# A change to a kernel

A Trainium2 kernel in raw Bass. Each change is traced through the code before it is run; then its result is given, and at the end why.

## The inputs

From the reference program:

~~~python
D_MODEL = 1024
BATCH = 1
SEQ = 256
DEPTH = 4
N_MIXERS = 3
N_A = (DEPTH + 2) // 3
N_B = (DEPTH + 1) // 3
N_C = DEPTH // 3
BLOCK = 128
N_META = 16
PAD = BLOCK - N_META
NEG = -1e30
DEEPNORM_ALPHA = (2.0 * DEPTH) ** 0.25
DEEPNORM_BETA = (8.0 * DEPTH) ** -0.25
LN_EPS = 1e-5
RMS_EPS = 1e-6
FOX_HEADS = 16
FOX_HEAD_DIM = 64
FOX_GATE_BIAS = 4.0
SWA_Q_HEADS = 16
SWA_KV_HEADS = 2
SWA_HEAD_DIM = 64
WINDOW = 128
ROPE_THETA = 500000.0
ROPE_DIM = SWA_HEAD_DIM // 4
MLA_HEADS = 16
MLA_Q_LORA = 384
MLA_KV_LORA = 256
MLA_NOPE = 64
MLA_ROPE = 32
MLA_V = 64
MLA_ROPE_THETA = 10000.0
D_FF = 2816
CONV_W = 3
kernel_name = "hybrid_fox_swa_mla_convffn_trunk"
~~~

The reference program's inputs, by name, type and shape:

~~~text
x: float32 [1, 256, 1024]
meta_tokens: float32 [16, 1024]
ln1_g: float32 [4, 1024]
ln1_b: float32 [4, 1024]
ln2_g: float32 [4, 1024]
ln2_b: float32 [4, 1024]
fox_w_in: float32 [2, 1024, 3088]
fox_b_f: float32 [2, 16]
fox_w_o: float32 [2, 1024, 1024]
swa_w_in: float32 [1, 1024, 1280]
swa_sinks: float32 [1, 16]
swa_w_o: float32 [1, 1024, 1024]
mla_w_a: float32 [1, 1024, 672]
mla_g_q: float32 [1, 384]
mla_g_kv: float32 [1, 256]
mla_w_uq: float32 [1, 384, 1536]
mla_w_ukv: float32 [1, 256, 2048]
mla_w_o: float32 [1, 1024, 1024]
ffn_w_in: float32 [4, 1024, 5632]
ffn_conv_w: float32 [4, 3, 5632]
ffn_conv_b: float32 [4, 5632]
ffn_w_out: float32 [4, 2816, 1024]
~~~

## The kernel

This version passes the check below. Parts that the changes do not touch are left out, as marked.

~~~python
from contextlib import ExitStack
import numpy as np
import concourse.bass as bass
from concourse import mybir
F32 = mybir.dt.float32
F32R = mybir.dt.float32r
ALU = mybir.AluOpType
ACT = mybir.ActivationFunctionType
P = 128
D = 1024
DC = D // P
SEQ = 256
N_META = 16
T = SEQ + N_META
# ... lines 15 to 19 left out
HEADS = 16
HD = 64
ROPE_DIM = HD // 4
WINDOW = 128
Q_LORA, KV_LORA, MLA_ROPE = 384, 256, 32
# ... lines 25 to 38 left out
PAIRS = HEADS // 2
ROPED0 = 1 + PAIRS + 1
CHUNKS = ((0, N_META), (N_META, N_META + P), (N_META + P, T))
SCOL = (0, 16, 160, 432)
SW = SCOL[3]
PCOL = (0, P, 3 * P)
# ... lines 45 to 57 left out
        before = {u for p in self.panels[:j] for u, _, _ in p}
# ... lines 59 to 62 left out
ROPE_PANELS = 4
def rope_head(name):
    return Stage(name, [[(0, r * QT + k, k) for k in range(QT)] for r in range(2)], 1, banks=2)
def latent_pairs(name):
    sizes = [QT] * (ROPE_PANELS - 2) + [QT, KT] * PAIRS
# ... lines 68 to 74 left out
MIXER = {
    "fox": [whole("v", 8, 4), whole("qk", 16, banks=2), whole("o", 8, 4)],
    "swa": [whole("vk", 2), whole("q", 8, banks=2), whole("o", 8, 4, shift=2)],
# ... lines 78 to 83 left out
    for kind in KINDS:
# ... lines 85 to 92 left out
NEXT = [s for a, kind in enumerate(KINDS) for s in
# ... lines 94 to 96 left out
TABLES = "natural_log_exp_and_others"
ROPES = [sum({"fox": 0, "swa": 1 + 8, "mla": 1 + 4}[k] for k in KINDS[:a + 1]) for a in range(DEPTH)]
def const_columns():
    at, n = {}, 0
    for name, width in (
        ("ident", P), ("ones", P), ("perm_swa", P), ("perm_mla", P),
        ("mask_causal", SW), ("mask_window", SW),
        ("cos_swa", T), ("sin_swa", T), ("cos_mla", T), ("sin_mla", T),
        ("ln", DEPTH * 2 * 2 * DC), ("conv", DEPTH * 2 * FC * 4), ("sinks", HEADS),
        ("gate_b", 2), ("gate_w", 2 * DC * 16), ("rms_g", 5), ("pick", HEADS),
# ... lines 107 to 110 left out
CONST, N_CONST = const_columns()
INITS = 8
def build_program(nc, x, weights, consts, out):
    with ExitStack() as ctx:
        def sb(name, shape, dt=F32):
            return ctx.enter_context(nc.sbuf_tensor(name, shape, dt))
        def sem(name):
            return ctx.enter_context(nc.semaphore(name))
        h_all = sb("h", [P, DC + 2, T])
        h, squares = h_all[:, 0:DC], h_all[:, DC:DC + 2]
# ... lines 121 to 124 left out
        with nc.sbuf_tensor("keys", [P, HEADS, T], F32) as keys:
            pass
        hid2 = sb("hid2", [P, 2, FC - FA, ROW], F32R)[:, :, :, 0:T]
        queries = sb("queries", [P, HEADS, T])
# ... lines 129 to 134 left out
        pick = sb("pick", [P, HEADS], F32R)
# ... lines 136 to 138 left out
        scores = sb("scores", [P, 2, SW])
# ... lines 140 to 142 left out
        neg_sinks = sb("neg_sinks", [P, HEADS])
# ... lines 144 to 147 left out
        totals = sb("totals", [P, 2, T])
        rstd = sb("rstd", [P, T])
        eps = sb("eps", [P, 4])
        lat_col = sb("lat_col", [P, 2, 3])
        q_scale = sb("q_scale", [P, 3])
        ps = ctx.enter_context(nc.psum_tensor("ps", [P, 8, 512], F32))
# ... lines 154 to 157 left out
        ident, ones = c("ident"), c("ones")
# ... lines 159 to 162 left out
        raw_landed = [sem(f"raw_landed{s}") for s in range(RING)]
        x_landed = [sem(f"x_landed{n}") for n in range(X_PARTS)]
        const_landed, out_stored = sem("const_landed"), sem("out_stored")
        hi_ready, lo_ready, w_used = sem("hi_ready"), sem("lo_ready"), sem("w_used")
        panel_done, bank_free = sem("panel_done"), sem("bank_free")
        init_done = sem("init_done")
        mean_done, mean_squared, mean_copied = sem("mean_done"), sem("mean_squared"), sem("mean_copied")
        sq_mean_done, var_done, std_done = sem("sq_mean_done"), sem("var_done"), sem("std_done")
        sums_added, centered = sem("sums_added"), sem("centered")
        squared, rescaled, norm_hi = sem("squared"), sem("rescaled"), sem("norm_hi")
        affine_done, h_ready, out_ready = sem("affine_done"), sem("h_ready"), sem("out_ready")
        taken, scored, masked = sem("taken"), sem("scored"), sem("masked")
        exped, normed, transposed = sem("exped"), sem("normed"), sem("transposed")
        pt_copied, mixed = sem("pt_copied"), sem("mixed")
        o_hi, o_split = sem("o_hi"), sem("o_split")
        v_turned, v_copied = sem("v_turned"), sem("v_copied")
        gate_hi_done, gate_split = sem("gate_hi_done"), sem("gate_split")
        gate_done, gate_act, decay_done = sem("gate_done"), sem("gate_act"), sem("decay_done")
        swapped, roped, rope_key = sem("swapped"), sem("roped"), sem("rope_key")
        key_roped = sem("key_roped")
# ... lines 183 to 188 stand in the diff
        class Own:
            def __init__(self, eng, s):
                self.eng, self.s, self.base, self.k = eng, s, 0, 0
                self.i, self.per, self.looping = 0, 0, False
            def turn(self, i, per, first=0):
                if not self.looping:
                    self.base += self.k
                self.i, self.per, self.k, self.looping = i, per, 0, True
                self.off = self.base - first * per
            def turned(self, turns):
                assert self.k == self.per, (self.k, self.per)
                self.base += turns * self.per
                self.k, self.looping = 0, False
            def mark(self, ins):
                ins.then_inc(self.s, 1)
                self.k += 1
                return self.i * self.per + (self.off + self.k) if self.looping else self.base + self.k
            def link(self, ins):
                self.eng.wait_ge(self.s, self.mark(ins))
        def bank(p, n=BANKS):
            return ps[:, p % n, 0:T]
# ... lines 210 to 227 left out
        def _(sp):
            sp.dma_start(raw[0][:], weights[0]).then_inc(raw_landed[0], 16)
            for n in range(X_PARTS):
                part = slice(n * DC // X_PARTS, (n + 1) * DC // X_PARTS)
# ... lines 232 to 250 left out
        def _(pe):
            def panel(s, u0, p0, i, j, rhs, ready, t0, freed=None, k0=0):
# ... lines 253 to 260 left out
                for n, (u, t, k) in enumerate(tiles):
# ... lines 262 to 279 left out
            def leading_panels(s, u0, p0, rhs, ready, count, t0, ks=range(DC)):
                for k in ks:
# ... lines 282 to 297 left out
            def leading_from_h(n, s, u0, p0, count, t0):
                slots = [(u0 + j) % RING for j in range(count)]
                banks = [bank(p0 + j + s.shift)[:, t0:T] for j in range(count)]
                for k in range(DC - 1):
                    at_k = slice(k * P, (k + 1) * P)
                    pe.wait_ge(norm_hi, 8 * n + k + 1)
                    for j, (b, slot) in enumerate(zip(banks, slots)):
# ... lines 305 to 315 left out
                at_k = slice((DC - 1) * P, DC * P)
                pe.wait_ge(h_ready, 8 * n + DC)
                for j, (b, slot) in enumerate(zip(banks, slots)):
# ... lines 319 to 357 left out
            def turn_value(m, where):
                b = ps[:, where]
                for ch in (2, 0, 1):
                    a, e = ch * P, min(T, (ch + 1) * P)
                    t = pe.transpose(b[0:e - a, ch * P:(ch + 1) * P], v_t(m)[:, a:e], ident)
                t.then_inc(v_turned, 1)
            def score(a, kind, hn):
                h0, s = HEADS * a, hn % 2
                q, key = queries[0:K_ROWS[kind], hn], keys[0:K_ROWS[kind], hn]
                if hn >= 2:
                    pe.wait_ge(masked, h0 + hn - 1)
                for ch, (lo, hi) in enumerate(CHUNKS):
                    m = pe.matmul(ps[0:hi - lo, 2 + s, SCOL[ch]:SCOL[ch + 1]], q[:, lo:hi], key[:, 0:hi],
                                  start=True, stop=True)
                m.then_inc(scored, 1)
            def score_pair(a, kind, m):
                if m:
                    pe.wait_ge(masked, HEADS * a + 2 * m)
                fox = kind == "fox"
                if fox:
                    for s in range(2):
                        hn = 2 * m + s
                        r = slice(HD * s, HD * s + HD)
                        pe.matmul(ps[:, 2 + s, 0:SW], pick[r, hn:hn + 1].broadcast_to([HD, P]),
                                  dec[r], start=True, stop=False)
                for ch, (lo, hi) in enumerate(CHUNKS):
                    hi_q = max(hi, P)
                    for s in range(2):
                        r = HD * s
                        ins = pe.matmul(ps[0:hi_q - lo, 2 + s, SCOL[ch]:SCOL[ch + 1]],
                                        queries[r:r + HD, m, lo:hi_q], keys[r:r + HD, m if fox else m // 4, 0:hi],
                                        start=not fox, stop=not fox or ch == 2)
                ins.then_inc(scored, 2)
            def turn(a, hn):
                h0 = HEADS * a
# ... lines 393 to 395 left out
                b, pr = ps[:, 4 + hn % 2], probs[:, hn % 4]
                def one(col, ch, key, keys_n=P):
                    q = P
                    c0 = PCOL[ch] + key
                    return pe.transpose(b[0:keys_n, col:col + q], pr[0:q, c0:c0 + keys_n], ident[0:q, 0:q])
# ... lines 401 to 406 left out
            def mix(a, kind, m):
                pe.wait_ge(pt_copied, HEADS * a + 2 * m + 2)
                pe.wait_ge(o_split, PAIRS * a + m)
                for n, (t, lo, c0) in enumerate(((0, 0, 0), (1, P, PT1), (2, 2 * P, PT2))):
                    for s in range(2):
                        hn = 2 * m + s
                        col = (hn // 8 if kind == "swa" else hn) * HD
                        ins = pe.matmul(ps[HD * s:HD * s + HD, 6, lo:T], v_tok[:, t, col:col + HD],
                                        probs_t[:, s, c0:c0 + T - lo], start=n == 0, stop=n == 2)
                ins.then_inc(mixed, 1)
            def output(n, stage, rhs, ready=None, after=None, lead=0, led=0):
# ... lines 418 to 420 left out
                pe.matmul(ps[:, 5, 0:T], ones, totals[:, 0, :], start=True, stop=False)
                pe.matmul(ps[:, 6, 0:T], ones, totals[:, 1, :], start=True, stop=False)
                pe.wait_ge(bank_free, p0 + 8)
                pe.matmul(ps[:, 5, 0:T], ones, h[:, 7, :], start=False, stop=True).then_inc(mean_done, 1)
                pe.wait_ge(squared, 8 * n + 8)
                pe.matmul(ps[:, 6, 0:T], ones, squares[:, 1, :], start=False, stop=True).then_inc(sq_mean_done, 1)
                if n < 2 * DEPTH - 1:
                    slot = LAYERS[(n + 1) // 2][NEXT[n]][1] % RING
                    pe.wait_ge(hi_ready, LAYERS[(n + 1) // 2][NEXT[n]][1] + 1)
                    with pe.Fori(0, WARM // 4):
                        for _ in range(4):
                            pe.matmul(ps[:, 7, 0:T], w_hi[slot][:, 0:P], w_hi[slot][:, P:P + T], start=True, stop=True)
            def third_panel(a, ks):
# ... lines 434 to 436 left out
                pe.wait_ge(masked, HEADS * (a + 1))
                pe.wait_ge(lo_ready, u0 + O_LEAD + 1)
                for k in ks:
# ... lines 440 to 444 left out
            def o_ready(a, kind, k):
                if k == 0:
                    pe.wait_ge(bank_free, LAYERS[a]["o"][2])
                if k == O_LED and kind != "mla":
                    turn(a, HEADS - 2)
                    turn(a, HEADS - 1)
# ... lines 451 to 456 left out
            def lead_o(a, kind, ks):
                s, u0, p0 = LAYERS[a]["o"]
                t0 = LAST_FROM["o"] if a == DEPTH - 1 else 0
                leading_panels(s, u0, p0, from_first, lambda k: o_ready(a, kind, k), O_LEAD, t0, ks)
            n_swap = [0]
            n_fox = 0
            for a, kind in enumerate(KINDS):
                nr = norm_ready(2 * a)
                if kind == "fox":
# ... lines 466 to 471 left out
                    def after_v(i, j):
# ... lines 473 to 477 left out
                        if m == 2:
                            pe.wait_ge(gate_split, 1)
                            for k in range(DC):
                                ghi, glo = (g[:, n_fox, k, :] for g in gate_parts)
                                out_ = ps[0:16, 6, 0:T]
# ... lines 483 to 519 left out
                elif kind == "swa":
                    perm = c("perm_swa")
                    gemm(a, "vk", from_h, nr, lead=2)
                    sq, uq, pq = LAYERS[a]["q"]
                    pv = LAYERS[a]["vk"][2]
                    first_swap = n_swap[0]
                    def swap(src, done, where=7):
                        pe.wait_ge(bank_free, done)
                        if n_swap[0] >= first_swap + 2:
                            pe.wait_ge(roped, n_swap[0])
                        pe.matmul(ps[:, where, 0:T], perm, src, start=True, stop=True).then_inc(swapped, 1)
                        n_swap[0] += 1
                    base = n_swap[0] + 1
                    for m in range(PAIRS + 2):
                        if m >= 2:
                            pe.wait_ge(roped, base + m - 1)
# ... lines 536 to 541 left out
                        if 1 <= m <= PAIRS:
                            swap(queries[:, m - 1, :], pq + m)
# ... lines 544 to 555 left out
                else:
                    perm = c("perm_mla")
                    pa = LAYERS[a]["a"][2]
                    sr, ur, pr = LAYERS[a]["r"]
                    _, uv, _ = LAYERS[a]["vt"]
                    sq, uq, pq = LAYERS[a]["qk"]
                    def sum_squares(ks):
# ... lines 563 to 570 stand in the diff
                            for k in ks:
                                ins = pe.matmul(ps[0:hi - lo, 5 if is_q else 4, n:n + 1], y[:, k % 4, lo:hi],
                                                ones[:, 0:1], start=k == ks[0], stop=k == ks[-1])
                        ins.then_inc(lat_sum, len(ks))
                    def swap(src):
                        pe.wait_ge(roped, n_swap[0])
                        pe.matmul(ps[:, 7, 0:T], perm, src, start=True, stop=True).then_inc(swapped, 1)
# ... lines 578 to 586 left out
                    def value_panel(n):
                        chunk, half = n // 2, n % 2
                        lo, hi = chunk * P, min(T, (chunk + 1) * P)
                        if n >= 2:
                            pe.wait_ge(vt_copied, n - 1)
                        out_ = ps[0:hi - lo, 2 + n % 2]
                        for k in range(KT):
# ... lines 594 to 597 left out
                            xhi, xlo = (x[:, LAT + QT + k, lo:hi] for x in (hid_hi, hid_lo))
# ... lines 599 to 603 left out
                            if n == 5 and k == 0:
                                m.then_inc(w_used, 1)
                        m.then_inc(vt_done, 1)
                    base = n_swap[0]
                    gemm(a, "a", from_h, nr, after=after_a, lead=3)
                    pe.wait_ge(bank_free, pa + 4)
                    panel(sr, ur, pr, 0, 0, from_latent(0), None, 0)
# ... lines 611 to 616 stand in the diff
                            swap_rope(n // 4)
                    for r in range(2):
                        panel(sq, uq, pq, 0, r, from_latent(0), None, 0)
                    for m in range(PAIRS + 1):
# ... lines 621 to 630 stand in the diff
                            score(a, kind, 2 * m - 1)
                        if m < PAIRS:
                            panel(sq, uq, pq, 0, 2 + 2 * m, from_latent(0), None, 0)
                            panel(sq, uq, pq, 0, 3 + 2 * m, from_latent(QT), None, 0)
                        else:
                            lead_o(a, kind, range(0, 5))
                            mix(a, kind, m - 3)
# ... lines 638 to 645 left out
                    turn(a, HEADS - 2)
                    turn(a, HEADS - 1)
                    mix(a, kind, PAIRS - 2)
                def after_o(i, j):
                    if i * 4 + j == O_LEAD - 1:
                        pe.wait_ge(masked, HEADS * (a + 1))
# ... lines 652 to 655 left out
        def _(act):
            own = Own(act, act_own)
            def split_hi(u):
# ... lines 659 to 662 left out
                act.activation(w_hi[slot][:], raw[slot][:], ACT.Copy).then_inc(hi_ready, 1)
# ... lines 664 to 672 left out
            def gemm(layer, name, evac=None, links=0, straight=False):
                s, _, p0 = LAYERS[layer][name]
                def turn(i):
                    own.turn(i, links)
# ... lines 677 to 686 left out
                own.turned(s.turns)
            n_v = [0]
            def copy_value(m, where):
                act.wait_ge(v_turned, n_v[0] + m + 1)
                b = ps[:, where]
                act.activation(v_tok[0:16, 2, m * P:(m + 1) * P], b[0:16, 2 * P:3 * P], ACT.Copy)
                act.activation(v_tok[:, 0:2, m * P:(m + 1) * P],
                               b[:, 0:2 * P].rearrange("p (c n) -> p c n", c=2), ACT.Copy).then_inc(v_copied, 1)
            def exps(a, kind, hn):
                h0, s = HEADS * a, hn % 2
                act.wait_ge(masked, h0 + hn + 1)
# ... lines 698 to 702 left out
                for ch, (lo, hi) in enumerate(CHUNKS):
                    r = hi - lo
                    ins = act.activation(probs[0:r, hn % 4, PCOL[ch]:PCOL[ch] + hi],
                                         scores[0:r, s, SCOL[ch]:SCOL[ch + 1]], ACT.Exp, scale=-1.0,
                                         bias=stats[0:r, s, 0, ch:ch + 1],
                                         accum_out=stats[0:r, s, 1, ch:ch + 1])
                ins.then_inc(exped, 1)
            def copy_turned(a, hn):
                s = hn % 2
                act.wait_ge(transposed, HEADS * a + hn + 1)
                if hn >= 2:
                    act.wait_ge(mixed, PAIRS * a + hn // 2)
                act.activation(probs_t[:, s, 0:PT2], ps[:, 4 + s, 0:PT2], ACT.Copy)
                act.activation(probs_t[0:TAIL, s, PT2:PTW], ps[0:TAIL, 4 + s, PT2:PTW],
                               ACT.Copy).then_inc(pt_copied, 1)
            def out_hi(a, m):
                act.wait_ge(mixed, PAIRS * a + m + 1)
                act.activation(hid_hi[:, m, :], ps[:, 6, 0:T], ACT.Copy).then_inc(o_hi, 1)
# ... lines 721 to 723 left out
            def square(n, k):
                p0 = LAYERS[n // 2]["down" if n % 2 else "o"][2]
                act.wait_ge(bank_free, p0 + k + 1)
                if k >= 2:
                    act.wait_ge(sums_added, 6 * n + max(1, k - 2))
                elif n and k == 1:
                    act.wait_ge(sq_mean_done, n)
                act.activation(squares[:, k % 2, :], h[:, k, :], ACT.Square).then_inc(squared, 1)
# ... lines 732 to 741 stand in the diff
                act.activation(mean_sq, ps[:, 5, 0:T], ACT.Square).then_inc(mean_squared, 1)
                act.activation(mean, ps[:, 5, 0:T], ACT.Copy).then_inc(mean_copied, 1)
                act.wait_ge(var_done, n + 1)
                own.link(act.activation(rstd[:], rstd[:], ACT.Ln, bias=eps[:, 0:1]))
                act.activation(rstd[:], rstd[:], ACT.Exp, scale=-0.5).then_inc(std_done, 1)
                last = n == 2 * DEPTH - 1
                for k in range(DC):
# ... lines 749 to 754 left out
            def affine(n, ks):
                for k in ks:
# ... lines 757 to 759 left out
            act.preload_act_table_set(TABLES)
            split_hi((0, 0, 1))
            for k in range(DC):
                if k % (DC // X_PARTS) == 0:
                    act.wait_ge(x_landed[k * X_PARTS // DC], 16)
                act.activation(h_hi[:, k, :], h[:, k, :], ACT.Copy).then_inc(norm_hi, 1)
# ... lines 766 to 768 left out
            for a, kind in enumerate(KINDS):
                if kind == "fox":
                    pq = LAYERS[a]["qk"][2]
                    def gate_act_ops():
# ... lines 773 to 777 left out
                        act.activation(z, ps[0:16, 6, 0:T], ACT.Identity, bias=bias)
                        own.link(act.activation(mag, ps[0:16, 6, 0:T], ACT.Abs, bias=bias))
                        own.link(act.activation(e, mag, ACT.Exp, scale=-1.0))
                        own.link(act.activation(u1, e, ACT.Identity, bias=1.0))
                        act.activation(lnu, u1, ACT.Ln).then_inc(gate_act, 1)
                    for m in range(PAIRS):
# ... lines 784 to 786 left out
                        if m == 1 and a == 0:
                            act.wait_ge(const_landed, 16)
                            act.wait_ge(init_done, INITS)
                            act.activation(gate_hi[:], c("gate_w"), ACT.Copy).then_inc(gate_hi_done, 1)
# ... lines 791 to 794 left out
                    def take_q(m):
                        act.wait_ge(panel_done, pq + 2 * m + 1)
                        act.activation(queries[:, m, :], bank(pq + 2 * m, 2), ACT.Copy,
# ... lines 798 to 822 left out
                elif kind == "swa":
                    gemm(a, "vk")
# ... lines 825 to 841 left out
                else:
# ... lines 843 to 851 left out
                    def latent_root(dst, src, n):
                        over = (SCALE["mla"] ** -2, 1.0)[n]
                        rows = dst.shape[0]
                        return act.activation(dst, src, ACT.Sqrt, scale=float(D) / (Q_LORA, KV_LORA)[n] * over,
                                              bias=eps[0:rows, (3, 1)[n]:(4, 2)[n]])
                    def after_a(i, j, pn):
                        if j < 5:
                            open_latent(j)
                        if j < 4:
                            affine(2 * a - 1, (2 * j, 2 * j + 1))
                    gemm(a, "a", after_a)
                    act.wait_ge(lat_sum, QT + KT)
# ... lines 864 to 870 stand in the diff
                    sr, ur, pr = LAYERS[a]["r"]
                    _, uv, _ = LAYERS[a]["vt"]
                    sq, _, pq = LAYERS[a]["qk"]
                    def take_r(r):
                        p = pr + r
                        act.wait_ge(panel_done, p + 1)
                        act.wait_ge(bank_free, p)
                        if r >= 2:
                            act.wait_ge(roped, ROPED0 + r - 1)
                        act.activation(y[:, 2 + r % 2, :], bank(p, 2), ACT.Copy).then_inc(bank_free, 1)
                    def copy_vt(n):
# ... lines 882 to 884 left out
                        if n == 0:
                            act.wait_ge(lat_scale, 1)
                        act.activation(v_tok[0:rows, chunk, half * 512:half * 512 + 512], ps[0:rows, 2 + n % 2],
                                       ACT.Copy, scale=lat_col[0:rows, 1, chunk:chunk + 1]).then_inc(vt_copied, 1)
                    def take_q(m):
                        p = pq + 2 + 2 * m
                        act.wait_ge(panel_done, p + 1)
# ... lines 892 to 909 stand in the diff
                            exps(a, kind, 2 * m - 2)
                        if m < PAIRS:
                            take_q(m)
                        if m:
                            exps(a, kind, 2 * m - 1)
                        if m < PAIRS:
                            split_panel(a, "qk", 2 + 2 * m)
# ... lines 917 to 924 left out
                copy_turned(a, HEADS - 2)
                if kind == "mla":
                    out_hi(a, PAIRS - 2)
                copy_turned(a, HEADS - 1)
# ... lines 929 to 934 left out
                def hidden_hi(k, dst):
                    act.wait_ge(gate_mul, k + 1)
                    act.activation(dst, gated[:], ACT.Copy).then_inc(hid_hi_done, 1)
# ... lines 938 to 965 left out
        def _(pool):
            own = Own(pool, pool_own)
# ... lines 968 to 974 left out
                pool.wait_ge(mean_copied, n + 1)
                pool.wait_ge(squared, 8 * n + 8)
                for k in range(CENTER_DVE, DC):
                    pool.tensor_tensor(h[:, k, :], h[:, k, :], mean, ALU.subtract).then_inc(centered, 1)
            pool.wait_ge(init_done, INITS)
            pool.wait_ge(const_landed, 16)
# ... lines 981 to 995 stand in the diff
                    pool.wait_ge(bank_free, k * 2 + (pu + 2 - 2 * FC * a))
                    pool.wait_ge(silu_done, k + 1)
                    if not (isinstance(k, int) and k == 0):
                        pool.wait_ge(hid_ready, k)
                    pool.tensor_tensor(gated[:], y[:, 2 * slot, :], y[:, 2 * slot + 1, :],
                                       ALU.mult).then_inc(gate_mul, 1)
                    pool.wait_ge(hid_hi_done, k + 1)
                    pool.tensor_tensor(lo, gated[:], hi.bitcast(F32), ALU.subtract).then_inc(hid_ready, 1)
# ... lines 1004 to 1016 left out
        def _(dve):
            own = Own(dve, dve_own)
            copy = dve.tensor_copy
            def tt(out_, a_, b_, op):
                return dve.tensor_tensor(out_, a_, b_, op)
            def split_lo(u, slot):
                dve.wait_ge(hi_ready, u + 1)
                tt(w_lo[slot][:], raw[slot][:], w_hi[slot][:].bitcast(F32), ALU.subtract).then_inc(lo_ready, 1)
            def split_units(layer, name, i, j):
                s, u0, _ = LAYERS[layer][name]
                for u in s.new_units(j):
                    first = u0 + u + AHEAD
                    if isinstance(i, int) and i * s.body_units + first >= N_UNITS:
                        continue
                    split_lo(i * s.body_units + first, first % RING)
            def gemm(layer, name, evac, links=0, before=None, straight=False, late=None):
                s, u0, p0 = LAYERS[layer][name]
                def turn(i):
                    if links is not None:
                        own.turn(i, links)
                    for j in range(s.body):
                        ending = late is not None and i == s.turns - 1 and j == s.body - 1
                        last_unit = (s.units - 1 + u0 + AHEAD, (s.units - 1 + u0 + AHEAD) % RING)
                        if not ending:
                            split_units(layer, name, i, j)
# ... lines 1042 to 1057 left out
                if links is not None:
                    own.turned(s.turns)
            def rope(qn, swap_no, cos, sin, dst, rows=P, where=7):
                tt(y[0:rows, 0, :], qn[0:rows], cos[0:rows], ALU.mult)
                dve.wait_ge(swapped, swap_no)
                own.link(tt(y[0:rows, 1, :], ps[0:rows, where, 0:T], sin[0:rows], ALU.mult))
                return tt(dst, y[0:rows, 0, :], y[0:rows, 1, :], ALU.add)
            def mask_scores(a, kind, hn):
                h0, s = HEADS * a, hn % 2
                mask = c("mask_window" if kind == "swa" else "mask_causal")
                dve.wait_ge(scored, h0 + hn + 1)
                for ch, (lo, hi) in enumerate(CHUNKS):
                    r, cols = hi - lo, slice(SCOL[ch], SCOL[ch + 1])
                    ins = dve.tensor_tensor_reduce(
                        out=scores[0:r, s, cols], in0=ps[0:r, 2 + s, cols],
                        in1=mask[0:r, cols], scale=q_scale[0:r, ch:ch + 1] if kind == "mla" else -1.0,
                        scalar=neg_sinks[0:r, hn:hn + 1] if kind == "swa" else 3.0e38, op0=ALU.add, op1=ALU.min,
                        accum_out=stats[0:r, s, 0, ch:ch + 1])
                ins.then_inc(masked, 1)
            def normalise(a, kind, hn):
                h0, s = HEADS * a, hn % 2
                dve.wait_ge(exped, h0 + hn + 1)
                total = stats[:, s, 1, :]
                if kind == "swa":
                    own.link(tt(rinv[:, s, :], total, sink_exp[:, s, :], ALU.add))
                    total = rinv[:, s, :]
                own.link(dve.reciprocal(rinv[:, s, :], total))
                for ch, (lo, hi) in enumerate(CHUNKS):
                    pr = probs[0:hi - lo, hn % 4, PCOL[ch]:PCOL[ch] + hi]
                    ins = dve.tensor_scalar(pr, pr, rinv[0:hi - lo, s, ch:ch + 1], None, ALU.mult)
                ins.then_inc(normed, 1)
            def out_lo(a, m):
                dve.wait_ge(o_hi, PAIRS * a + m + 1)
                tt(hid_lo[:, m, :], ps[:, 6, 0:T], hid_hi[:, m, :].bitcast(F32), ALU.subtract).then_inc(o_split, 1)
            def output(n, stage):
                def with_square(i):
                    return h_all[:, i:DC + i % 2 + 1:DC + i % 2 - i]
                def add_sums(k):
# ... lines 1096 to 1100 left out
                    tt(totals[:], with_square(0) if k == 1 else totals[:], with_square(k),
                       ALU.add).then_inc(sums_added, 1)
# ... lines 1103 to 1110 left out
                def join(i, j, b, pn):
                    k = i * 4 + j
                    dve.scalar_tensor_tensor(h[:, k, :], h[:, k, :], ALPHA, b,
                                             ALU.mult, ALU.add).then_inc(bank_free, 1)
# ... lines 1115 to 1118 left out
                tt(rstd[:], ps[:, 6, 0:T], mean_sq, ALU.subtract).then_inc(var_done, 1)
                dve.wait_ge(mean_copied, n + 1)
                shifted = {}
                def center(k):
                    shifted[k] = own.mark(tt(h[:, k, :], h[:, k, :], ps[:, 5, 0:T], ALU.subtract))
# ... lines 1124 to 1126 left out
                def lo_part(k):
                    dve.wait_ge(norm_hi, 8 * (n + 1) + k + 1)
                    dve.scalar_tensor_tensor(h_lo[:, k, :], h[:, k, :], ln_par[:, n, 1, k:k + 1],
                                             h_hi[:, k, :].bitcast(F32), ALU.add, ALU.subtract).then_inc(h_ready, 1)
# ... lines 1131 to 1144 left out
            for k in range(DC):
                dve.wait_ge(norm_hi, k + 1)
                tt(h_lo[:, k, :], h[:, k, :], h_hi[:, k, :].bitcast(F32), ALU.subtract).then_inc(h_ready, 1)
# ... lines 1148 to 1150 left out
            for a, kind in enumerate(KINDS):
                if kind == "fox":
# ... lines 1153 to 1155 left out
                    zero = squares[0:16, 0, :]
                    def decay_guard():
                        dve.wait_ge(gate_act, n_fox + 1)
                        own.link(dve.tensor_scalar(u1, u1, -1.0, None, ALU.add))
                        own.link(dve.tensor_scalar(zero, u1, 0.0, None, ALU.is_equal))
                        tt(lnu, lnu, zero, ALU.add)
                        own.link(tt(u1, u1, zero, ALU.add))
                    def decay_quotient():
                        own.link(dve.reciprocal(u1, u1))
                    def decay_steps():
                        own.link(tt(lnu, lnu, u1, ALU.mult))
                        own.link(tt(lnu, lnu, e, ALU.mult))
                        own.link(dve.tensor_scalar(z, z, -1.0, 0.0, ALU.mult, ALU.max))
                        own.link(tt(lnu, lnu, z, ALU.add))
                        own.link(dve.tensor_scalar(zero, zero, 0.0, 1.0, ALU.mult, ALU.add))
                    def decay_rows():
                        if a == 0:
                            own.link(copy(pick[:], c("pick")))
                        row = scores[0:16, 0, :]
                        total = row[:, SCOL[2]:SCOL[3]]
                        own.link(dve.tensor_tensor_scan(total, zero, lnu, 0.0, ALU.mult, ALU.add))
                        copy(row[:, SCOL[0]:SCOL[1]], total[:, 0:CHUNKS[0][1]])
                        own.link(copy(row[:, SCOL[1]:SCOL[2]], total[:, 0:CHUNKS[1][1]]))
                        copy(dec[HD:HD + 16], row)
                        own.link(copy(dec[0:16], row))
                        tt(dec[32:48], row, dec[0:16].bitcast(F32), ALU.subtract)
                        tt(dec[96:112], row, dec[0:16].bitcast(F32), ALU.subtract).then_inc(decay_done, 1)
# ... lines 1183 to 1187 left out
                    def before_v(i, j):
                        m = i * 4 + j
                        if m == 1 and a == 0:
                            dve.wait_ge(const_landed, 16)
                            dve.wait_ge(gate_hi_done, 1)
                            tt(gate_lo[:], c("gate_w"), gate_hi[:].bitcast(F32), ALU.subtract).then_inc(gate_split, 1)
                        if m == 4:
                            if a == 0:
                                dve.wait_ge(const_landed, 16)
                                dve.wait_ge(init_done, INITS)
                                own.link(dve.tensor_scalar(neg_sinks[:], c("sinks"), -1.0, None, ALU.mult))
# ... lines 1199 to 1206 left out
                    def take_k(m):
                        dve.wait_ge(panel_done, pq + 2 * m + 2)
                        b = bank(pq + 2 * m + 1, 2)
                        copy(keys[:, m, :], b).then_inc(bank_free, 2)
                    for m in range(PAIRS + 1):
                        if m >= 3:
                            out_lo(a, m - 3)
                        if m:
                            mask_scores(a, kind, 2 * m - 2)
                            mask_scores(a, kind, 2 * m - 1)
                        if m > 1:
                            normalise(a, kind, 2 * m - 2)
# ... lines 1219 to 1229 stand in the diff
                    n_fox += 1
                elif kind == "swa":
                    cos, sin = c("cos_swa"), c("sin_swa")
                    pq = LAYERS[a]["q"][2]
# ... lines 1234 to 1243 stand in the diff
                    n_v += 1
                    base = n_swap
                    def rope_keys():
                        own.link(rope(q_rope[:, 0, :], base, cos, sin, q_rope[:, 0, :], where=6))
                        for g in range(2):
                            for r in range(2):
                                ins = copy(keys[64 * r:64 * r + 64, g, :], q_rope[64 * g:64 * g + 64, 0, :])
                        ins.then_inc(roped, 1)
                    def rope_q(m):
# ... lines 1253 to 1271 stand in the diff
                            dve.wait_ge(bank_free, pq + m + 1)
                        if m == 0:
                            rope_keys()
                    n_swap += 8
                else:
                    cos, sin = c("cos_mla"), c("sin_mla")
                    g0 = CONST["rms_g"][0]
# ... lines 1279 to 1281 left out
                    kv_rstd = squares[:, 1, :]
# ... lines 1283 to 1292 left out
                    def scales():
                        dve.wait_ge(lat_std, 1)
                        dve.reciprocal(lat_col[0:N_META, 1, 2:3], lat_col[0:N_META, 1, 2:3])
                        dve.reciprocal(lat_col[:, 1, 0:2], lat_col[:, 1, 0:2]).then_inc(lat_scale, 1)
                        own.link(dve.reciprocal(q_scale[:], lat_col[:, 0, :]))
                        own.link(dve.tensor_scalar(q_scale[:], q_scale[:], -1.0, None, ALU.mult))
                    def rope_key_rows():
                        dve.wait_ge(bank_free, LAYERS[a]["a"][2] + 6)
                        own.link(tt(scores[0:32, 0, 0:T], gated[0:32, :], cos[0:32], ALU.mult))
                        dve.wait_ge(swapped, base)
                        tt(scores[0:32, 1, 0:T], ps[0:32, 7, 0:T], sin[0:32], ALU.mult).then_inc(roped, 1)
                        dve.wait_ge(roped, base)
                        tt(scores[0:32, 0, 0:T], scores[0:32, 0, 0:T], scores[0:32, 1, 0:T],
                           ALU.add).then_inc(key_roped, 1)
                    def rope_r(m):
                        dve.wait_ge(bank_free, pr + m + 1)
                        dve.wait_ge(lat_sum, QT + KT)
                        dve.wait_ge(roped, base + m)
# ... lines 1311 to 1320 stand in the diff
                        b = bank(p, 2)
                        tt(keys[0:64, 2 * m, :], b[0:64], kv_rstd[0:64], ALU.mult)
                        tt(keys[0:64, 2 * m + 1, :], b[64:128], kv_rstd[64:128], ALU.mult).then_inc(bank_free, 2)
                    gemm(a, "a", close_latent, links=None, straight=True)
                    n_swap += 1
                    base = n_swap
                    assert base == ROPED0
                    scales()
                    rope_key_rows()
                    split_unit(ur + AHEAD)
# ... lines 1331 to 1337 stand in the diff
                        split_units(a, "qk", 0, r)
                    for m in range(PAIRS + 1):
                        if m == PAIRS:
                            out_lo(a, m - 4)
# ... lines 1342 to 1354 stand in the diff
                            split_units(a, "qk", 0, 3 + 2 * m)
                        else:
                            out_lo(a, m - 3)
                        if m in (1, 4):
                            rope_r(2 + m // 4)
                    n_swap += 4
                out_lo(a, PAIRS - 2)
                out_lo(a, PAIRS - 1)
                output(2 * a, "o")
                def conv(i, j, b, pn):
# ... lines 1365 to 1370 left out
                    own.link(dve.scalar_tensor_tensor(yj[:, 1:T], b[:, 0:T - 1], col(1), yj[:, 1:T],
                                                      ALU.mult, ALU.add))
                    dve.scalar_tensor_tensor(yj[:, 2:T], b[:, 0:T - 2], col(0), yj[:, 2:T],
                                             ALU.mult, ALU.add).then_inc(bank_free, 1)
# ... lines 1375 to 1386 left out
def down_units(w):
# ... lines 1388 to 1390 left out
    for u, n in enumerate(DOWN_TILES):
# ... lines 1392 to 1394 left out
def layer_units(a, kind, inp):
# ... lines 1396 to 1404 left out
    else:
# ... lines 1406 to 1408 left out
        uq = inp["mla_w_uq"][j].reshape(Q_LORA, HEADS, HD + MLA_ROPE)
        ukv = inp["mla_w_ukv"][j].reshape(KV_LORA, HEADS, 2 * HD)
        rope = panels(uq[:, :, HD:].reshape(Q_LORA, HEADS * MLA_ROPE))
        queries, keys = panels(uq[:, :, :HD].reshape(Q_LORA, D)), panels(ukv[:, :, :HD].reshape(KV_LORA, D))
        tiles = [rope[r][:, k] for r in range(2, ROPE_PANELS) for k in range(QT)]
        for m in range(PAIRS):
            tiles += [queries[m][:, k] for k in range(QT)] + [keys[m][:, k] for k in range(KT)]
# ... lines 1416 to 1418 left out
        mixer = [units(wide), units(uq[:, :, HD:].reshape(Q_LORA, HEADS * MLA_ROPE), 2)[:1], values, qk,
# ... lines 1420 to 1423 left out
def rope_tables(dim, theta, period):
    inv = (np.float32(theta) ** (-np.arange(0, dim, 2, dtype=np.float32) / np.float32(dim))).astype(np.float32)
    ang = np.arange(T, dtype=np.float32)[:, None] * inv[None, :]
    cos, sin = np.ones((P, T), np.float32), np.zeros((P, T), np.float32)
# ... lines 1428 to 1436 left out
def masks():
    both = []
    for window in (T, WINDOW):
        m = np.full((P, SW), NEG, np.float32)
        for ch, (lo, hi) in enumerate(CHUNKS):
            q, k = np.arange(lo, hi)[:, None], np.arange(hi)[None, :]
            seen = (k <= q) & ((q - k < window) | (k < N_META))
            m[:hi - lo, SCOL[ch]:SCOL[ch + 1]] = np.where(seen, 0.0, NEG)
        both.append(m)
    return both
def const_block(inp):
    block = np.zeros((P, N_CONST), np.float32)
    def put(name, a, rows=P):
        lo, hi = CONST[name]
        block[:rows, lo:hi] = a.reshape(rows, hi - lo)
    put("ident", np.eye(P, dtype=np.float32))
    put("ones", np.full((P, P), 1.0 / D, np.float32))
# ... lines 1454 to 1465 left out
    put("sinks", np.broadcast_to(inp["swa_sinks"][0], (P, HEADS)))
    put("gate_b", inp["fox_b_f"].T, HEADS)
    put("gate_w", inp["fox_w_in"][:, :, 3 * D:].reshape(2, DC, P, HEADS).transpose(2, 0, 1, 3))
    g = np.concatenate([inp["mla_g_q"][0], inp["mla_g_kv"][0]])
    put("rms_g", g.reshape(5, P).T)
    pick = np.zeros((P, HEADS), np.float32)
    for piece in range(4):
        pick[32 * piece:32 * piece + HEADS] = np.eye(HEADS, dtype=np.float32)
    put("pick", pick)
    return block
def kernel(**inputs):
# ... lines 1477 to 1480 left out
    arrays = {
        "in_x": np.ascontiguousarray(tokens.T.reshape(DC, P, T)),
        "in_weights": np.concatenate([u for a, kind in enumerate(KINDS) for u in layer_units(a, kind, inp)], 0),
# ... lines 1484 to 1493 left out
~~~

## The check

Each version is built for the chip and then run in the instruction-level simulator with its race detector on. The run must end, and the outputs must be finite and agree with the reference within bounds. A version can fail by a data race, a semaphore race, a deadlock, NaN or inf, wrong values, a read of memory that it has not written, or a refusal by the build. The simulator fills memory that was never written with NaN and refuses most reads of bytes that still belong to an earlier tile.

## Change 1, to the kernel above

~~~diff
--- before.py
+++ after.py
@@ -183,6 +183,7 @@
         lat_sq, lat_sum, lat_std, lat_hi, lat_scale = (
             sem(n) for n in ("lat_sq", "lat_sum", "lat_std", "lat_hi", "lat_scale"))
         vt_done, vt_copied, q_taken = (sem(n) for n in ("vt_done", "vt_copied", "q_taken"))
+        lat_spread, rope_rows = sem("lat_spread"), sem("rope_rows")
         conv_begun, silu_done, gate_mul, hid_hi_done, hid_ready = (
             sem(n) for n in ("conv_begun", "silu_done", "gate_mul", "hid_hi_done", "hid_ready"))
         dve_own, act_own, pool_own = sem("dve_own"), sem("act_own"), sem("pool_own")
@@ -563,8 +564,6 @@
                         is_q = ks[0] == 0
                         for k in ks:
                             pe.wait_ge(lat_sq, k + 1)
-                            if not is_q:
-                                pe.matmul(ps[:, 6, 0:T], ones, y[:, k % 4, :], start=k == ks[0], stop=k == ks[-1])
                         cols = ((0, P), (N_META, N_META + P), (N_META + P, T)) if is_q else \
                             ((0, P), (P, 2 * P), (2 * P, T))
                         for n, (lo, hi) in enumerate(cols):
@@ -611,6 +610,11 @@
                     panel(sr, ur, pr, 0, 1, from_latent(0), None, 0)
                     pe.wait_ge(bank_free, pa + 6)
                     swap(gated[:])
+                    pe.wait_ge(lat_scale, 1)
+                    for n, (lo, hi) in enumerate(((0, P), (P, 2 * P), (2 * P, T))):
+                        ins = pe.matmul(ps[:, 6, lo:hi], lat_col[0:hi - lo, 1, n:n + 1].broadcast_to([hi - lo, P]),
+                                        ident[0:hi - lo, 0:hi - lo], start=True, stop=True)
+                    ins.then_inc(lat_spread, 1)
                     for n in range(6):
                         value_panel(n)
                         if n in (1, 5):
@@ -621,10 +625,10 @@
                         p = pq + 2 + 2 * m
                         if m == 1:
                             pe.wait_ge(vt_copied, 6)
+                        if m == 1:
+                            pe.wait_ge(rope_key, 16)
                         if m:
-                            pe.wait_ge(rope_key, (m - 1) // 2 + 1)
-                        if m:
-                            pe.wait_ge(roped, base + 2 + (m - 1) // 2)
+                            pe.wait_ge(rope_rows, 64 * ((m - 1) // 2 + 1))
                             pe.wait_ge(q_taken, m)
                             pe.wait_ge(bank_free, p)
                             score(a, kind, 2 * m - 2)
@@ -732,10 +736,10 @@
             def output(n, stage):
                 def after(i, j, pn):
                     k = i * 4 + j
+                    if k == 1 and n % 2:
+                        act.preload_act_table_set(TABLES)
                     if k:
                         square(n, k - 1)
-                if n % 2:
-                    act.preload_act_table_set(TABLES)
                 gemm(n // 2, stage, after, straight=True)
                 square(n, 7)
                 act.wait_ge(mean_done, n + 1)
@@ -864,7 +868,6 @@
                     latent_root(lat_col[:, 1, 0:2], ps[:, 4, 0:2], 1)
                     latent_root(lat_col[0:N_META, 1, 2:3], ps[0:N_META, 4, 2:3], 1)
                     latent_root(lat_col[:, 0, :], ps[:, 5, 0:3], 0).then_inc(lat_std, 1)
-                    latent_root(squares[:, 1, :], ps[:, 6, 0:T], 1).then_inc(lat_std, 1)
                     act.preload_act_table_set(TABLES)
                     def split_unit(u):
                         split_hi((u, u % RING, u // RING + 1))
@@ -892,18 +895,33 @@
                         for s in range(2):
                             ins = act.activation(queries[0:HD, 2 * m + s, :], bank(p, 2)[HD * s:HD * s + HD], ACT.Copy)
                         ins.then_inc(q_taken, 1)
+                    def place_rope(r):
+                        act.wait_ge(roped, ROPED0 + r + 1)
+                        for t in range(4):
+                            act.dma_start(queries[64:96, 4 * r + t, :],
+                                          totals[32 * t:32 * t + 32, r % 2, :]).then_inc(rope_rows, 16)
                     for r in range(2):
                         take_r(r)
+                    act.wait_ge(lat_spread, 1)
+                    act.activation(squares[:, 1, :], ps[:, 6, 0:T], ACT.Copy).then_inc(lat_std, 1)
                     split_unit(ur + AHEAD)
                     for n in range(6):
                         copy_vt(n)
                         if n == 0:
+                            act.wait_ge(key_roped, 1)
+                            act.dma_start(keys[64:96, :, :], scores[0:32, 0, 0:T].unsqueeze(1).broadcast_to(
+                                [32, HEADS, T])).then_inc(rope_key, 16)
                             split_unit(uv + AHEAD)
+                        if n == 2:
+                            place_rope(0)
                     split_unit(uv + 1 + AHEAD)
                     for r in range(2):
                         split_panel(a, "qk", r)
                         take_r(2 + r)
+                    place_rope(1)
                     for m in range(PAIRS + 1):
+                        if m in (3, 6):
+                            place_rope(m // 3 + 1)
                         if m >= 4:
                             out_hi(a, m - 4)
                         if m:
@@ -981,15 +999,6 @@
             for a, kind in enumerate(KINDS):
                 if kind == "mla":
                     pool.wait_ge(affine_done, 8 * 2 * a)
-                    pool.wait_ge(key_roped, 1)
-                    pool.tensor_copy(keys[64:96, 0:4, :],
-                                     scores[0:32, 0, 0:T].unsqueeze(1).broadcast_to([32, 4, T])).then_inc(rope_key, 1)
-                    pool.wait_ge(rope_key, 1)
-                    pool.wait_ge(masked, HEADS * a + 2)
-                    for j in range(1, 4):
-                        pool.tensor_copy(keys[64:96, 4 * j:4 * j + 4, :],
-                                         keys[64:96, 0, :].unsqueeze(1).broadcast_to([32, 4, T])).then_inc(rope_key, 1)
-                    pool.wait_ge(rope_key, 4)
                 norm(2 * a, "o")
                 pu = LAYERS[a]["up"][2]
                 def gate(k, slot, hi, lo):
@@ -1219,11 +1228,8 @@
                             normalise(a, kind, 2 * m - 1)
                         if m < PAIRS:
                             split_units(a, "qk", 0, 2 * m)
-                            if m == 0:
-                                take_k(m)
+                            take_k(m)
                             split_units(a, "qk", 0, 2 * m + 1)
-                            if m:
-                                take_k(m)
                         if m == 1:
                             normalise(a, kind, 0)
                             normalise(a, kind, 1)
@@ -1234,10 +1240,10 @@
                     def vk_evac(i, j, b, pn):
                         copy(v_t(1) if j == 0 else q_rope[:, 0, :], b).then_inc(bank_free, 1)
                     pv = LAYERS[a]["vk"][2]
-                    split_units(a, "vk", 0, 0)
                     for j in range(2):
                         dve.wait_ge(panel_done, pv + j + 1)
                         vk_evac(0, j, bank(pv + j), pv + j)
+                    split_units(a, "vk", 0, 0)
                     split_units(a, "vk", 0, 1)
                     dve.wait_ge(bank_free, pv + 2)
                     n_swap += 1
@@ -1253,19 +1259,21 @@
                         dve.wait_ge(roped, base + m)
                         qn = queries[:, m, :]
                         rope(qn, base + m + 1, cos, sin, qn).then_inc(roped, 1)
-                    for m in range(PAIRS + 2):
-                        if m >= 4:
-                            out_lo(a, m - 4)
-                        if m >= 2:
+                    for m in range(PAIRS + 3):
+                        if m >= 3:
+                            normalise(a, kind, 2 * m - 5)
+                        if 2 <= m < PAIRS + 2:
                             mask_scores(a, kind, 2 * m - 4)
                             mask_scores(a, kind, 2 * m - 3)
                         if 1 <= m <= PAIRS:
                             rope_q(m - 1)
-                        if m >= 2:
-                            normalise(a, kind, 2 * m - 4)
-                            normalise(a, kind, 2 * m - 3)
+                        if 4 <= m < PAIRS + 2:
+                            out_lo(a, m - 4)
                         if m < PAIRS:
                             split_units(a, "q", 0, m)
+                        if 2 <= m < PAIRS + 2:
+                            normalise(a, kind, 2 * m - 4)
+                        if m < PAIRS:
                             dve.wait_ge(panel_done, pq + m + 1)
                             dve.tensor_scalar(queries[:, m, :], bank(pq + m, 2), SCALE["swa"], None,
                                               ALU.mult).then_inc(bank_free, 1)
@@ -1311,10 +1319,9 @@
                         tt(y[:, 0, :], y[:, 2 + m % 2, :], cos, ALU.mult)
                         dve.wait_ge(swapped, base + m + 1)
                         own.link(tt(y[:, 1, :], ps[:, 7, 0:T], sin, ALU.mult))
-                        for t in range(4):
-                            r = slice(32 * t, 32 * t + 32)
-                            ins = tt(queries[64:96, 4 * m + t, :], y[r, 0, :], y[r, 1, :], ALU.add)
-                        ins.then_inc(roped, 1)
+                        if m >= 2:
+                            dve.wait_ge(rope_rows, 64 * (m - 1))
+                        tt(totals[:, m % 2, :], y[:, 0, :], y[:, 1, :], ALU.add).then_inc(roped, 1)
                     def take_k(m):
                         p = pq + 3 + 2 * m
                         dve.wait_ge(panel_done, p + 1)
@@ -1331,7 +1338,6 @@
                     rope_r(0)
                     split_unit(uv + AHEAD)
                     dve.wait_ge(lat_std, 2)
-                    own.link(dve.reciprocal(kv_rstd, kv_rstd))
                     rope_r(1)
                     split_unit(uv + 1 + AHEAD)
                     for r in range(2):
@@ -1342,13 +1348,12 @@
                         if m:
                             mask_scores(a, kind, 2 * m - 2)
                             mask_scores(a, kind, 2 * m - 1)
+                        if m < PAIRS:
+                            take_k(m)
                         if 4 <= m < PAIRS:
                             out_lo(a, m - 4)
                         if m:
                             normalise(a, kind, 2 * m - 2)
-                        if m < PAIRS:
-                            take_k(m)
-                        if m:
                             normalise(a, kind, 2 * m - 1)
                         if m < PAIRS:
                             split_units(a, "qk", 0, 2 + 2 * m)
~~~

### Trace

1. Hunks in order.
 - Semaphores `lat_spread` and `rope_rows` are added.
 - PE: the bank 6 sum of squares is dropped. Three broadcast matmuls into bank 6 are added after `lat_scale`.
 - PE score waits become `rope_key` 16 and `rope_rows` 64 per group.
 - ACT: the table preload moves inside `after`. The Sqrt of bank 6 becomes a Copy after `lat_spread`.
 - ACT: `place_rope` issues four DMAs, `totals` to `queries[64:96]`. One DMA fills `keys[64:96]`.
 - Pool: its key copies go.
 - DVE: fox `take_k`, swa splits and loop, `rope_r` into `totals`, the removed reciprocal, and mla `take_k` are moved or altered.

2. Broadcast matmul. Is the value right? `lat_col[0:hi-lo,1,n:n+1]`, broadcast to 128 columns, times `ident` gives column q equal to `lat_col[q]` on all partitions. Shapes are K=128,128,16 and N=128,128,16. `scales()` takes the reciprocal before raising `lat_scale`, so bank 6 already holds the inverse root and the dropped reciprocal is accounted for. For n=2 only rows 0:16 are read, and these are written. Each matmul has start=True over its own columns with nothing accumulating across them, so clearing bits does no harm. The bank fits 272 fp32. Closed.

3. Order around it. PE waits `lat_scale`, DVE raises it after `lat_std` 1, and ACT raises that after `lat_sum`. ACT then waits `lat_spread`, copies to `squares[:,1]`, and raises `lat_std` to 2. DVE waits 2 before `take_k`. DVE's `rope_key_rows` needs the swap of `gated`, which PE issues before the new wait. No cycle.

4. Keys. ACT waits `key_roped` 1 and sends `scores[0:32,0]` into 16 heads at rows 64:96. PE waits `rope_key` 16 before `score(0)`. DVE overwrites `scores` only after `scored`, so the DMA's source is safe. `take_k` writes rows 0:64 only. KINDS holds one mla layer, because N_C = 4//3 = 1, so 16 is the only target. Pool's later `norm` still waits `mean_copied`. Closed.

5. Rope counts. `rope_r(r)` leaves `roped` at ROPED0+r+1, which matches `place_rope(r)`. PE at m=1,2 asks 64; at m=3 128; at m=5 192; at m=7 and 8 256. ACT issues r=0 after `copy_vt(2)`, r=1 before the loop, r=2 at m=3 and r=3 at m=6. DVE makes r=2 at m=1 and r=3 at m=4. Each is issued before the first PE need, so no cycle appears in the printed lines. Later use of `totals` in `output` follows `scored` for the last heads, behind `rope_rows` 256.

6. Which increments can meet `rope_rows` 64? `place_rope(0)` issues four DMAs of 16, and `place_rope(1)` four more on the same semaphore. ACT's second call waits only `roped` ROPED0+2, raised by `rope_r(1)`. For m=1 the guard `if m >= 2: dve.wait_ge(rope_rows, ...)` is skipped. `take_r(2)` and `take_r(3)` wait on `roped` too. No printed wait by ACT, or by anything ACT waits on before that point, covers the first four DMAs. All eight may therefore be in flight, towards 128.

7. Does one queue give the order? The Trainium skill's page on DMA: Bandwidth & Descriptors states that completion is not FIFO per issuing engine, and that with two DMAs in flight sharing a semaphore a wait can pass on the later one's increments. So PE's `pe.wait_ge(rope_rows, 64)` at m=1 can pass on part of r=1's counts while rows of r=0 are missing. DVE's wait of 64 before `rope_r(2)` rewrites `totals[:,0]` has the same defect.

8. Do later groups repeat it? `rope_r(2)` waits 64, not 128, so r=1's DMAs may still be open when r=2's are issued. PE's 128 at m=3 may be met by a mixture of r=1 and r=2. Elsewhere the kernel uses a semaphore per slot (`raw_landed`) and per part (`x_landed`). Within one group the full 64 alone would be sound; it is the overlap of groups that opens the question.

9. Swa loop. Normalise covers 2m-4 for m=2..9 (0..14) and 2m-5 for m=3..10 (1..15), so all 16 heads once. Before `mask_scores(2m-3)` rewrites `scores[:,1]`, `normalise(2m-5)` has waited for its exp. `out_lo(m-4)` now follows `rope_q(m-1)`. PE's order of `mix` and `swap` lies partly in omitted lines, so the printed code shows no cycle.

10. Swa split after both evacuations: does panel 1 still find its unit? `gemm(a,"vk",...,lead=2)` works on both slots together. In mla, `rope_r(0)` is reached after only `split_unit(ur + AHEAD)`, yet it needs a swap after value panel 1. `vt` has two units, and the `n == 5 and k == 0` release suggests that each panel uses both. Both point to AHEAD of at least 2, which suffices. Fox `take_k(m)` before the second split uses the order m=0 already had.

11. Mla `take_k(m)` before `normalise`: PE's m-th panels follow `score(2m-1)`, which needs `masked` 2m-1. DVE has already done both masks. The PE hunk shows no turn between these scores. Closed. The preload lands before the first square of the stage, and later Ln and Exp find the set loaded.

12. Weighing: data values, bank use and the wait chain hold as printed. The one fault is the `rope_rows` threshold of 64 with two groups of DMAs unordered. Its effect on values depends on timing, since several microseconds usually separate the groups. A race detector that treats DMA completions as unordered would flag it at the wait itself. If it instead credits one queue with ordered completions, the version passes. The forecast is a semaphore race, with real doubt.

Verdict before the run: it fails with a semaphore race (chance of passing: 45 in 100).

### Result

The version failed with a semaphore race.

~~~text
SemaphoreRace: PE (I-4158) waits for semaphore $158 rope_rows >= 64, which can be met by Activation (I-9374) (incremented it to 16), Activation (I-9375) (incremented it to 32), Activation (I-9376) (incremented it to 48), Activation (I-9377) (incremented it to 64) and also by Activation (I-9399) (incremented it to 80), Activation (I-9400) (incremented it to 96), Activation (I-9401) (incremented it to 112), Activation (I-9402) (incremented it to 128): on hardware the wait may pass after either.
~~~

## Trying a fix

Step 6 found this fault. PE's `rope_rows` >= 64 is the m = 1 wait; I-9374 to I-9377 are `place_rope(0)`, reaching 64, and I-9399 to I-9402 are `place_rope(1)`, reaching 128. Step 8's later waits need the same separation: one semaphore per `totals` half.

~~~diff
--- before.py
+++ after.py
@@ -184,5 +184,5 @@
             sem(n) for n in ("lat_sq", "lat_sum", "lat_std", "lat_hi", "lat_scale"))
         vt_done, vt_copied, q_taken = (sem(n) for n in ("vt_done", "vt_copied", "q_taken"))
-        lat_spread, rope_rows = sem("lat_spread"), sem("rope_rows")
+        lat_spread, rope_rows = sem("lat_spread"), [sem(f"rope_rows{s}") for s in range(2)]
         conv_begun, silu_done, gate_mul, hid_hi_done, hid_ready = (
             sem(n) for n in ("conv_begun", "silu_done", "gate_mul", "hid_hi_done", "hid_ready"))
@@ -629,5 +629,5 @@
                             pe.wait_ge(rope_key, 16)
                         if m:
-                            pe.wait_ge(rope_rows, 64 * ((m - 1) // 2 + 1))
+                            pe.wait_ge(rope_rows[(m - 1) // 2 % 2], 64 * ((m - 1) // 4 + 1))
                             pe.wait_ge(q_taken, m)
                             pe.wait_ge(bank_free, p)
@@ -900,5 +900,5 @@
                         for t in range(4):
                             act.dma_start(queries[64:96, 4 * r + t, :],
-                                          totals[32 * t:32 * t + 32, r % 2, :]).then_inc(rope_rows, 16)
+                                          totals[32 * t:32 * t + 32, r % 2, :]).then_inc(rope_rows[r % 2], 16)
                     for r in range(2):
                         take_r(r)
@@ -1321,5 +1321,5 @@
                         own.link(tt(y[:, 1, :], ps[:, 7, 0:T], sin, ALU.mult))
                         if m >= 2:
-                            dve.wait_ge(rope_rows, 64 * (m - 1))
+                            dve.wait_ge(rope_rows[m % 2], 64)
                         tt(totals[:, m % 2, :], y[:, 0, :], y[:, 1, :], ALU.add).then_inc(roped, 1)
                     def take_k(m):
~~~

Groups 0 and 2 now share one semaphore, 1 and 3 the other. DVE waits for 64 before `rope_r(2)` or `rope_r(3)` raises `roped`, so each later group's increments follow the counted ones. PE asks 64, 64, 128 and 128 for the four groups. One more semaphore is needed, and no wait is added. A second fault in the reordered loops or the left-out lines, hidden by the first error, is the main remaining doubt. Chance of passing: 80 in 100.

The patched version passed the check.

The pass confirms that no wait on `rope_rows` can now be met by the other group; it does not test each reordered hunk alone, and the patched version was not run on a chip. The patch cures the fault. Groups 0 and 1 may still be in flight together, and it costs one more semaphore. The same indexing mends PE's waits for 128 and DVE's waits before `rope_r(2)` and `rope_r(3)`, and the printed lines show no other place to mend.

## Why change 1 failed

The Trainium skill's DMA page gives the deciding rule: completion is not FIFO per issuing engine, and DMAs in flight that share a semaphore can fill each other's count. Before the change DVE wrote `queries[64:96]` itself and the last of its four additions raised `roped`, so no DMA completion entered the count. On a chip PE could score with rows of `queries[64:96]` not landed, a stale read of the kind that page reports for shared semaphores; not run on a chip here.

The trace in hindsight. The forecast was right. Step 6 decided it by counting eight DMAs with nothing between the groups, and step 7 named the wait. One detail is false: step 11 says that `score(2m-1)` needs `masked` 2m-1, but `score` waits `pe.wait_ge(masked, h0 + hn - 1)`, which for hn = 2m-1 is 2m-2 above `h0`; DVE has done more masks than that before `take_k(m)`, so the step's conclusion stands. The result settles step 12's doubt whether the checker credits one queue with ordered completions: for the increments that this wait counts, it does not. The patched version keeps the broadcast matmuls, the key DMA, the swa loop and the reordered `take_k`, so those doubts close for the check. Step 9 left PE's `mix` order to omitted lines, and step 10 guessed AHEAD from the unit counts.

To carry over. When groups of DMAs count up one semaphore and a wait asks for less than the whole total, check that the increments it does not count are ordered after that wait or after the increments it counts; otherwise the threshold can be met by a later group, even from one issuing engine.
